# A change to a kernel

A Trainium2 kernel in Tile for eight cores. Each change is traced through the code before it is run; then its result is given, and at the end why.

## The inputs

From the reference program:

~~~python
D_MODEL = 1024
BATCH = 1
SEQ = 256
DEPTH = 2
GRID_W = 64
CTX_LEN = 256
N_HEADS = 8
N_KV_HEADS = 2
HEAD_DIM = 128
Q_PER_KV = N_HEADS // N_KV_HEADS
ROPE_THETA = 10000.0
Q_BLOCK = 128
GLA_HEADS = 4
GLA_DK = D_MODEL // 2 // GLA_HEADS
GLA_DV = D_MODEL // GLA_HEADS
GLA_RANK = 16
GLA_TAU = 16.0
GLA_CHUNK = 64
CONV_CH = D_MODEL
CONV_WIDTH = 31
D_FF = -(-8 * D_MODEL // (3 * 256)) * 256
ALPHA = (2.0 * DEPTH) ** 0.25
BETA = (8.0 * DEPTH) ** -0.25
NORM_EPS = 1e-6
ATT_Q = N_HEADS * HEAD_DIM
ATT_KV = N_KV_HEADS * HEAD_DIM
GLA_K = GLA_HEADS * GLA_DK
GLA_V = GLA_HEADS * GLA_DV
N_BRANCH = 3
MEM_SPLITS = (ATT_KV, ATT_KV, GLA_K, GLA_V, 2 * GLA_RANK)
REST_SPLITS = (ATT_Q, GLA_K, GLA_V, 2 * CONV_CH, N_BRANCH * D_MODEL)
MEM_COLS = sum(MEM_SPLITS)
IN_COLS = MEM_COLS + sum(REST_SPLITS)
kernel_name = 'hybrid_gla_conformer_gqa_diffusion_trunk'
_drawn_inputs = setup_float32
def setup_float32(seed: int = 0) -> dict:
    key = jax.random.key(0)
    ks = jax.random.split(key, 27)
    def nrm(i, shape, scale):
        return jax.random.normal(ks[i], shape, jnp.float32) * scale
    D = D_MODEL
    L = DEPTH
    return {
        'x': nrm(0, (BATCH, SEQ, D), 1.0),
        'c': nrm(1, (BATCH, D), 1.0),
        'ctx': nrm(2, (BATCH, CTX_LEN, D), 1.0),
        'c_ctx': nrm(3, (D,), 1.0),
        'w_ada': nrm(4, (L, D, 6 * D), 0.3 * D ** -0.5),
        'b_ada': nrm(5, (L, 6 * D), 0.02),
        'w_in': nrm(6, (L, D, IN_COLS), D ** -0.5),
        'q_norm': 1.0 + nrm(7, (L, HEAD_DIM), 0.02),
        'k_norm': 1.0 + nrm(8, (L, HEAD_DIM), 0.02),
        'w_att_o': nrm(9, (L, ATT_Q, D), ATT_Q ** -0.5),
        'gla_w_a2': nrm(10, (L, 2, GLA_RANK, GLA_K), GLA_RANK ** -0.5),
        'gla_b_a': nrm(11, (L, 2, GLA_K), 0.5),
        'gla_norm': 1.0 + nrm(12, (L, GLA_DV), 0.02),
        'w_gla_o': nrm(13, (L, GLA_V, D), GLA_V ** -0.5),
        'conv_w_dw': nrm(14, (L, CONV_WIDTH, 1, CONV_CH), CONV_WIDTH ** -0.5),
        'conv_b_dw': nrm(15, (L, CONV_CH), 0.02),
        'conv_ln_g': 1.0 + nrm(16, (L, CONV_CH), 0.02),
        'conv_ln_b': nrm(17, (L, CONV_CH), 0.02),
        'w_conv_o': nrm(18, (L, CONV_CH, D), CONV_CH ** -0.5),
        'w_out': nrm(19, (L, D, D), BETA * D ** -0.5),
        'ln1_g': 1.0 + nrm(20, (L, D), 0.02),
        'ln1_b': nrm(21, (L, D), 0.02),
        'w_ff_gate': nrm(22, (L, D, D_FF), D ** -0.5),
        'w_ff_up': nrm(23, (L, D, D_FF), D ** -0.5),
        'w_ff_down': nrm(24, (L, D_FF, D), BETA * D_FF ** -0.5),
        'ln2_g': 1.0 + nrm(25, (L, D), 0.02),
        'ln2_b': nrm(26, (L, D), 0.02),
    }
def setup_float32(seed=0):
    import zlib
    import numpy as np
    out = dict(_drawn_inputs(seed))
    spreads = {}
    factors = {'ctx': 8.0,
     'c_ctx': 8.0,
     'b_ada': 6.691,
     'q_norm': 8.0,
     'k_norm': 8.0,
     'w_att_o': 7.242,
     'gla_w_a2': 8.0,
     'gla_b_a': 8.0,
     'gla_norm': 28.108,
     'conv_b_dw': 8.0,
     'conv_ln_g': 29.324,
     'conv_ln_b': 28.357}
    for name, (base, spread) in spreads.items():
        noise = np.random.default_rng([zlib.crc32(name.encode()), seed]).standard_normal(out[name].shape)
        drawn = base * np.exp(spread * noise) if base else spread * noise
        out[name] = jnp.asarray(drawn.astype(out[name].dtype))
    for name, factor in factors.items():
        out[name] = (out[name] * factor).astype(out[name].dtype)
    return out
def setup_inputs():
    return {k: jnp.asarray(v).astype(jnp.bfloat16) for k, v in setup_float32(0).items()}
~~~

## The kernel

This version passes the check below. Parts that the changes do not touch are left out, as marked.

~~~python
import numpy as np
import ml_dtypes
import concourse.bass as bass
import concourse.tile as tile
from concourse import mybir
BF = mybir.dt.bfloat16
F32 = mybir.dt.float32
F16 = mybir.dt.float16
ACT = mybir.ActivationFunctionType
ALU = mybir.AluOpType
ALL8 = ("core_a", "core_b", "hbm")
GROUPS = [list(range(8))]
D = 1024
ALPHA = (2.0 * 2) ** 0.25
EPS = 1e-6
HD = 128
FF = 352
FT = [(0, 128), (128, 128), (256, 96)]
LNEXP = "natural_log_exp_and_others"
WARM_RS, WARM_AG = 8, 14
# ... lines 21 to 30 stand in the diff
        "x": (None, ALL8, None),
        "ctx": (None, ALL8, None),
        "w_att_o": (None, None, ALL8),
        "w_gla_o": (None, None, ALL8),
        "w_conv_o": (None, None, ALL8),
        "w_out": (None, ALL8, None),
        "w_ff_gate": (None, None, ALL8),
        "w_ff_up": (None, None, ALL8),
        "w_ff_down": (None, ALL8, None),
        "conv_w_dw": (None, None, None, ALL8),
        "conv_b_dw": (None, ALL8),
        "conv_ln_g": (None, ALL8),
        "conv_ln_b": (None, ALL8),
    }
def _tables():
    t = np.arange(128)[:, None]
    i = np.arange(128)[None, :]
# ... lines 48 to 53 left out
    for h in LEVELS:
        blk_t, blk_i = t // (2 * h), i // (2 * h)
        same = blk_t == blk_i
        rt, ri = (t // h) % 2 == 1, (i // h) % 2 == 1
        qf.append(same & ri & rt & (t <= i))
        qb.append(same & ~ri & ~rt & (t >= i))
# ... lines 60 to 65 left out
    for p in (0.0, 1.0):
        q = 1.0 - p
        parts = [np.concatenate([np.asarray(a, np.float32) for a in qf], 1), p * le,
# ... lines 69 to 83 left out
    tt = np.arange(256)
# ... lines 85 to 110 left out
def _emit(tc, nc, ins, out, cst, wts, act, tmp, psp):
    V, S, T = nc.vector, nc.scalar, nc.tensor
    nid = [0]
    def uid(s):
        nid[0] += 1
        return f"{s}_{nid[0]}"
    def ps(dt=F32, n=512):
        return psp.tile([128, n], dt, name=uid("ps"), tag="ps")
    def tt(shape, dt, tag, bufs=None):
        if bufs is None:
            size = int(np.prod(shape[1:])) * (4 if dt == F32 else 2)
            if 256 < size <= 1024:
                return tmp.tile(shape, dt, name=uid(tag), tag="t1k", bufs=10)
            if 1024 < size <= 2048:
                return tmp.tile(shape, dt, name=uid(tag), tag="t2k", bufs=8)
            bufs = 2
        return tmp.tile(shape, dt, name=uid(tag), tag=tag, bufs=bufs)
    def big(shape, dt, tag, bufs=1):
        return act.tile(shape, dt, name=uid(tag), tag=tag, bufs=bufs)
    dma, adma, pdma = nc.sync.dma_start, nc.scalar.dma_start, nc.gpsimd.dma_start
    pid = nc.sync.partition_id()
# ... lines 132 to 136 left out
    tabs, mask_np = _tables()
# ... lines 138 to 148 left out
    swap_t, ident = rope_t[:, 0:128], rope_t[:, 128:256]
# ... lines 150 to 162 left out
        dma(out=w[:], in_=ins["w_ada"][l, :, bass.ds(pid * 128 + m * 1024, 128)].rearrange("(k p) c -> p k c", p=128))
# ... lines 164 to 166 left out
    dma(out=brow0[:], in_=ins["b_ada"][0].rearrange("(m c) -> m c", m=6)[:, bass.ds(pid * 128, 128)])
    svrow = {}
    def load_small(l, q):
        r = cst.tile([70, 128], BF, name=f"svrow{l}")
        q(out=r[0:31, :], in_=ins["conv_w_dw"][l, :, 0, :])
        for n, nm in enumerate(("conv_b_dw", "conv_ln_g", "conv_ln_b", "q_norm", "k_norm")):
            q(out=r[31 + n:32 + n, :], in_=ins[nm][l:l + 1, :])
        q(out=r[36:38, :], in_=ins["gla_norm"][l].rearrange("(k p) -> k p", p=128))
        for n, nm in enumerate(("ln1_g", "ln1_b", "ln2_g", "ln2_b")):
            q(out=r[38 + 8 * n:46 + 8 * n, :], in_=ins[nm][l].rearrange("(k p) -> k p", p=128))
        svrow[l] = r
    ones_d = cst.tile([128, 128], BF, name="ones_d")
# ... lines 179 to 189 left out
    lnsc_t = cst.tile([128, 1], F32, name="lnsc_t")
# ... lines 191 to 197 left out
    def warm(n):
        p = psp.tile([128, 512], F32, name=uid("warm"), tag="pog", bufs=1)
        for _ in range(n):
            T.matmul(p[:], lhsT=ident, rhs=wrm[:], start=True, stop=True)
    OFF = {"a": (4640, 1, 128), "g": (5664, 1, 128), "q": (2080, 1, 128), "k": (0, 4, 128), "v": (256, 4, 128),
           "kg": (512, 2, 128), "qg": (3104, 2, 128), "r": (3616, 2, 256),
           "ga": (6688, 1, 128), "gg": (7712, 1, 128), "gc": (8736, 1, 128)}
    def load(l, nm):
        w_in = ins["w_in"]
        if nm in OFF:
            base, div, n = OFF[nm]
            w = wts.tile([128, 8, n], BF, name=f"w_{nm}{l}", tag="w_" + SHARE.get(nm, nm), bufs=1)
            gate(w[0:1, 0, 0:1])
            off = (pid if div == 1 else pid // div) * n + base
            dma(out=w[:], in_=w_in[l, :, bass.ds(off, n)].rearrange("(k p) c -> p k c", p=128))
        elif nm == "vg":
# ... lines 214 to 216 left out
            dma(out=w[:, :, 0:256], in_=w_in[l, :, bass.ds((pid // 2) * 256 + 1024, 256)].rearrange("(k p) c -> p k c", p=128))
            dma(out=w[:, :, 256:288], in_=w_in[l, :, 2048:2080].rearrange("(k p) c -> p k c", p=128))
        elif nm == "a2":
            w = wts.tile([33, 256], BF, name=f"w_a2{l}", tag="w_a2", bufs=1)
            V.memset(w[:], 0.0)
            for d in range(2):
                dma(out=w[16 * d:16 * d + 16, 128 * d:128 * d + 128], in_=ins["gla_w_a2"][l, d, :, bass.ds((pid // 2) * 128, 128)])
                dma(out=w[32:33, 128 * d:128 * d + 128], in_=ins["gla_b_a"][l, d:d + 1, bass.ds((pid // 2) * 128, 128)])
        elif nm in ("w_conv_o", "w_att_o", "w_gla_o"):
            w = wts.tile([128, 8, 128], BF, name=f"{nm}{l}", tag=nm, bufs=1)
            gate(w[0:1, 0, 0:1])
            dma(out=w[:], in_=ins[nm][l].rearrange("(k p) c -> p k c", p=128))
        elif nm == "out":
            w = wts.tile([128, 1024], BF, name=f"w_out{l}", tag="w_out", bufs=1)
            gate(w[0:1, 0:1])
            dma(out=w[:], in_=ins["w_out"][l])
        elif nm in ("w_ff_gate", "w_ff_up"):
            w = wts.tile([128, 8, FF], BF, name=f"{nm}{l}", tag=nm, bufs=1)
            gate(w[0:1, 0, 0:1])
            gate(w[0:1, 4, 0:1])
            src = ins[nm][l].rearrange("(k p) c -> p k c", p=128)
            dma(out=w[:, 0:4, :], in_=src[:, 0:4, :])
            dma(out=w[:, 4:8, :], in_=src[:, 4:8, :])
        elif nm == "dn":
            w = wts.tile([128, 3, 1024], BF, name=f"w_dn{l}", tag="w_dn", bufs=1)
            for n, (o, sz) in enumerate(FT):
                gate(w[0:1, n, 0:1])
                dma(out=w[0:sz, n, :], in_=ins["w_ff_down"][l, o:o + sz, :])
# ... lines 245 to 251 stand in the diff
    load(0, "g")
    load(0, "a")
    load(0, "k")
    gated[0] = True
    load_small(0, dma)
    cs_t = cst.tile([128, 1024], F16, name="cs_t")
    dma(out=cs_t[:], in_=cs_d[:])
    ones_f = cst.tile([16, 256], F32, name="ones_f")
    dma(out=ones_f[:], in_=nc.inline_tensor(_sel(), name="sel")[:])
    cos_t, sin_t = cs_t[:, 0:512], cs_t[:, 512:1024]
    p0 = ps(BF)
    T.transpose(p0[:, 0:16], crow[:], ident[0:16, 0:16])
    cT = cst.tile([128, 22], F32, name="cT")
    V.tensor_copy(cT[:, 0:16], p0[:, 0:16])
    def sigmoid(dst, src, shape, tag):
        e = tt(shape, F32, "sg_e" + tag)
        V.tensor_scalar(e[:], src, -40.0, None, op0=ALU.max)
        S.activation(e[:], e[:], ACT.Exp, scale=-1.0)
        S.activation(e[:], e[:], ACT.Ln, bias=1.0)
        S.activation(dst, e[:], ACT.Exp, scale=-1.0)
    def sigmoid_steps(dst, src, shape, tag):
        e = tt(shape, F32, "sg_e" + tag)
        V.tensor_scalar(e[:], src, -40.0, None, op0=ALU.max)
        yield
        S.activation(e[:], e[:], ACT.Exp, scale=-1.0)
        yield
        S.activation(e[:], e[:], ACT.Ln, bias=1.0)
        yield
        S.activation(dst, e[:], ACT.Exp, scale=-1.0)
# ... lines 281 to 285 left out
    xT = act.tile([128, 8, 64], BF, name="xT0")
# ... lines 287 to 293 left out
    def mods(items, nm, bias, cc=None, sem=None, rcv=None):
        n = len(items)
        pm = ps()
        for c, (l, m) in enumerate(items):
            for k in range(8):
                T.matmul(pm[:, 2 * c:2 * c + 2], lhsT=wada[l, m][:, k, :], rhs=cs[:, :, k], start=(k == 0), stop=(k == 7))
        snd = cst.tile([128, n, 2], F32, name=f"modsnd{nm}")
        for c, (l, m) in enumerate(items):
            V.tensor_scalar(snd[:, c, :], pm[:, 2 * c:2 * c + 2], bias[:, m:m + 1], 1.0 if m in (1, 4) else 0.0,
                            op0=ALU.add, op1=ALU.add)
        if cc is not None:
            inc = cc.remote_dma_broadcast_einops(rcv[:], snd[:], remote_sem=sem, repeat="R p m v -> S p R m v")
            cc.wait_inc(sem, inc, acquire=[rcv[:]])
            return rcv
        rcv = cst.tile([128, 8, n, 2], F32, name=f"modrcv{nm}")
        with tc.collective(replica_groups=GROUPS, shared_outs=[rcv[:]], sems=1) as cc:
            (sem,) = cc.sems
            inc = cc.remote_dma_broadcast_einops(rcv[:], snd[:], remote_sem=sem, repeat="R p m v -> S p R m v")
            cc.wait_inc(sem, inc, acquire=[rcv[:]])
        return rcv
    def bk(ap, n, t):
        return ap.unsqueeze(1).to_broadcast([128, n, t])
    def rstd_of(dst, src, sc=1.0):
        S.activation(dst, src, ACT.Ln, bias=eps_t[:], scale=sc)
        S.activation(dst, dst, ACT.Exp, scale=-0.5)
    def normalize0(z, nt):
        pm = ps()
        for k in range(8):
            T.matmul(pm[:, 0:nt], lhsT=ones_d[:], rhs=z[:, k, :], start=(k == 0), stop=(k == 7))
        xc = tt([128, 8, nt], F32, "ln_xc")
        V.tensor_tensor(xc[:], z, bk(pm[:, 0:nt], 8, nt), op=ALU.subtract)
        sq = tt([128, 8, nt], BF, "ln_sq")
        S.activation(sq[:], xc[:], ACT.Square)
        pv = ps()
        for k in range(8):
            T.matmul(pv[:, 0:nt], lhsT=ones_d[:], rhs=sq[:, k, :], start=(k == 0), stop=(k == 7))
        rs = tt([128, nt], F32, "ln_rs")
        rstd_of(rs[:], pv[:, 0:nt])
# ... lines 332 to 352 stand in the diff
    sv = []
    ident_h = cst.tile([128, 128], F16, name="ident_h")
    V.tensor_copy(ident_h[:], ident)
    al_hi = cst.tile([128, 128], F16, name="al_hi")
    V.tensor_scalar(al_hi[:], ident, float(np.float16(ALPHA)), None, op0=ALU.mult)
    al_lo = cst.tile([128, 128], F16, name="al_lo")
    V.tensor_scalar(al_lo[:], ident, float(np.float16(ALPHA - float(np.float16(ALPHA)))), None, op0=ALU.mult)
    def small_vecs(l):
        pt = ps(BF)
        T.transpose(pt[:, 0:70], svrow[l][:], ident[0:70, 0:70])
        s = cst.tile([128, 70], F32, name=f"sv{l}")
        V.tensor_copy(s[:], pt[:, 0:70])
        sv.append(s)
    diag = []
    def make_diag(l):
        d = cst.tile([128, 31, 128], BF, name=f"diag{l}", tag="diag", bufs=1)
# ... lines 369 to 382 stand in the diff
    small_vecs(0)
    make_diag(0)
    tab = cst.tile([128, TCOLS], BF, name="tab")
    mask = cst.tile([128, 1024], BF, name="mask")
    def load_tabs():
        gate(tab[0:1, 0:1])
        dma(out=tab[:], in_=tab_d[bass.ds(pid % 2, 1)].rearrange("o p c -> (o p) c"))
# ... lines 390 to 395 stand in the diff
        N = 256 * ns
# ... lines 397 to 419 stand in the diff
        gall = big([128, 8, 2, ns, 128], BF, "gall")
        prod = {}
        def conv(cc):
            pg = proj(w["g"], ns)
            yield
            sg = tt([128, N], BF, "c_sg")
            yield from sigmoid_steps(sg[:], pg[:, 0:N], [128, N], "n")
            pa = proj(w["a"], ns)
            yield
            V.tensor_tensor(ypad[:, 0:ns, 15:271], pa[:, 0:N].rearrange("p (s t) -> p s t", s=ns),
                            sg[:].rearrange("p (s t) -> p s t", s=ns), op=ALU.mult)
            yield 1
            pc = ps()
            for k in range(31):
                T.matmul(pc[:, 0:N].rearrange("p (s t) -> p s t", s=ns), lhsT=diag[l][:, k, :], rhs=ypad[:, 0:ns, k:k + 256],
                         start=(k == 0), stop=(k == 30))
                if k == 15:
                    yield 1
                elif k % 4 == 3:
                    yield
            yc = tt([128, N], BF, "c_y", bufs=1)
            S.activation(yc[:], pc[:, 0:N], ACT.Identity, bias=svl[:, 31:32])
            yield
            y2 = tt([128, N], BF, "c_y2")
            V.tensor_tensor(y2[:], yc[:], yc[:], op=ALU.mult)
            yield 1
            st = tt([2, N], F32, "c_st")
            p1 = ps()
            T.matmul(p1[0:2, 0:N], lhsT=ones_1[:, 0:2], rhs=yc[:], start=True, stop=False)
            T.matmul(p1[0:2, 0:N], lhsT=ones_1[:, 1:3], rhs=y2[:], start=False, stop=True)
            V.tensor_copy(st[:], p1[0:2, 0:N])
            inc = cc.remote_dma_broadcast_einops(stall[:], st[:], remote_sem=cc.sems[0], repeat="R c n -> S (R c) n")
            cc.wait_inc(cc.sems[0], inc, acquire=[stall[:]])
# ... lines 453 to 455 left out
            p2 = ps()
            T.matmul(p2[:, 0:N], lhsT=ones_f[:, 128:256], rhs=stall[:], start=True, stop=True)
            yield
            mu2 = tt([128, N], F32, "c_mu2")
            S.activation(mu2[:], p1[:, 0:N], ACT.Square)
            yield
            V.tensor_tensor(mu2[:], p2[:, 0:N], mu2[:], op=ALU.subtract)
            V.tensor_scalar(mu2[:], mu2[:], 0.0, None, op0=ALU.max)
            yield
            S.activation(mu2[:], mu2[:], ACT.Ln, bias=eps_t[:])
            xc = tt([128, N], F32, "c_xc")
            V.tensor_tensor(xc[:], yc[:], p1[:, 0:N], op=ALU.subtract)
            yield
            S.activation(mu2[:], mu2[:], ACT.Exp, scale=-0.5)
            yield
            V.scalar_tensor_tensor(xc[:], xc[:], svl[:, 32:33], mu2[:], op0=ALU.mult, op1=ALU.mult)
            e = tt([128, N], F32, "c_e")
            V.tensor_scalar(e[:], xc[:], svl[:, 33:34], -40.0, op0=ALU.add, op1=ALU.max)
            yield
            S.activation(e[:], e[:], ACT.Exp, scale=-1.0)
            yield
            S.activation(e[:], e[:], ACT.Ln, bias=1.0)
            yield
            S.activation(e[:], e[:], ACT.Exp, scale=-1.0)
            yield
            yo = tt([128, N], BF, "c_yo")
            V.scalar_tensor_tensor(yo[:], xc[:], svl[:, 33:34], e[:], op0=ALU.add, op1=ALU.mult)
            inc = cc.remote_dma_broadcast_einops(call[:], yo[:], remote_sem=cc.sems[1], repeat="R p n -> S p R n")
            cc.wait_inc(cc.sems[1], inc, acquire=[call[:]])
# ... lines 485 to 491 stand in the diff
                S.activation(sq[:], pq[:, 0:n], ACT.Square)
                heads[nm] = (n, pq, sq, nrm, bias)
                yield 1
            mid, rss = {}, {}
            for nm in ("k", "q"):
                n, pq, sq, nrm, bias = heads[nm]
                pss = ps()
                T.matmul(pss[:, 0:n], lhsT=ones_h[:], rhs=sq[:], start=True, stop=True)
                rss[nm] = pss, tt([128, n], F32, "at_rs")
            yield
            for nm in ("k", "q"):
                S.activation(rss[nm][1][:], rss[nm][0][:, 0:heads[nm][0]], ACT.Ln, bias=eps_t[:])
                yield
            for nm in ("k", "q"):
                n, pq, sq, nrm, bias = heads[nm]
                rs = rss[nm][1]
                S.activation(rs[:], rs[:], ACT.Exp, scale=-0.5, bias=bias)
                yield
                qs = tt([128, n], F16, "at_qs" + nm, bufs=1)
                V.scalar_tensor_tensor(qs[:], pq[:, 0:n], nrm, rs[:], op0=ALU.mult, op1=ALU.mult)
# ... lines 512 to 514 left out
            for nm in ("k", "q"):
                n, qs = heads[nm][0], mid[nm]
                psw = ps()
                T.matmul(psw[:, 0:n], lhsT=swap_t, rhs=qs[:], start=True, stop=True)
                t2 = tt([128, n], F16, "at_t2")
                V.tensor_tensor(t2[:], qs[:], cos_t[:, 0:n], op=ALU.mult)
# ... lines 521 to 538 left out
            for s in range(ns):
                kt = [0, 1, 2, 3] if s == 0 else [2, 3]
                k0, nk = 128 * kt[0], 128 * len(kt)
                sc = []
# ... lines 543 to 564 left out
            for s in range(ns):
                kt = [0, 1, 2, 3] if s == 0 else [2, 3]
                nk = 128 * len(kt)
                PT = tt([128, 4, 256], BF, "at_pt")
# ... lines 569 to 575 left out
                for a in range(2):
                    dst, src = PT[:, 0:len(kt), 128 * a:128 * a + 128], pts[a][:, 0:nk].rearrange("p (n c) -> p n c", c=128)
# ... lines 578 to 588 left out
                if s == ns - 1:
                    inc = cc.remote_dma_broadcast_einops(aall[:], oT[:], remote_sem=cc.sems[2], repeat="R p n -> S p R n")
                    cc.wait_inc(cc.sems[2], inc, acquire=[aall[:]])
                yield 1
        def gla(cc):
            vg = tt([128, 4, 256], BF, "gl_v", bufs=1)
            glr = tt([128, 4, 32], F16, "gl_lr")
            for j in range(4):
                off, s = (own32, oth32)[j % 2], j // 2
# ... lines 598 to 614 left out
            pzs, es = [], []
            for jj in range(2):
                pz = ps()
# ... lines 618 to 636 left out
            kg = tt([128, 2, 2, 128], F16, "gl_k", bufs=1)
# ... lines 638 to 643 left out
            qg = tt([128, ns, 128], F16, "gl_q", bufs=1)
# ... lines 645 to 752 left out
            M = 128 * ns
# ... lines 754 to 756 left out
            sq = tt([128, 2, M], BF, "gl_sq")
# ... lines 758 to 764 left out
            rs = tt([128, M], F32, "gl_rs")
# ... lines 766 to 769 left out
            inc = cc.remote_dma_broadcast_einops(gall[:], ogb[:].rearrange("p h (s t) -> p h s t", s=ns), remote_sem=cc.sems[3],
                                                 repeat="R p h s t -> S p R h s t")
            cc.wait_inc(cc.sems[3], inc, acquire=[gall[:]])
            yield 1
        def rgate():
            M = 128 * ns
# ... lines 776 to 780 left out
            yield from sigmoid_steps(sr[:].rearrange("p h n -> p (h n)"), pr[:, 0:2 * M], [128, 2 * M], "n")
            srb = tt([128, 2, M], BF, "gl_sr", bufs=1)
            for h in range(2):
                V.scalar_tensor_tensor(srb[:, h, :], pr[:, M * h:M * h + M], svl[:, 36 + h:37 + h], sr[:, h, :],
                                       op0=ALU.mult, op1=ALU.mult)
# ... lines 786 to 788 left out
        def mgate(nm):
            pgt = proj(w[nm], ns)
            yield
            sgm = tt([128, N], BF, "m_" + nm, bufs=1)
            yield from sigmoid_steps(sgm[:], pgt[:, 0:N], [128, N], "n")
            st_[nm] = sgm
            yield 1
        def oproj(nm, src, gnm, dst):
            py = ps()
            for k in range(8):
                if nm != "w_gla_o":
                    T.matmul(py[:, 0:N], lhsT=w[nm][:, k, :], rhs=src[:, k, :], start=(k == 0), stop=(k == 7))
                else:
                    g, h = k // 2, k % 2
                    T.matmul(py[:, 0:N].rearrange("p (s r t) -> p s r t", s=ns, r=2), lhsT=w[nm][:, k, :],
                             rhs=src[:, 2 * g:2 * g + 2, h, :, :].rearrange("p r s t -> p s r t"), start=(k == 0), stop=(k == 7))
            if "mm" not in st_:
                st_["mm"] = tt([128, N], BF, "m_mm", bufs=1)
                V.tensor_tensor(st_["mm"][:], py[:, 0:N], st_[gnm][:], op=ALU.mult)
                return
            t = tt([128, N], BF, "m_t")
# ... lines 810 to 815 stand in the diff
        with tc.collective(replica_groups=GROUPS, shared_outs=souts, sems=len(souts)) as cc:
# ... lines 817 to 829 stand in the diff
                    oproj("w_conv_o", call, "gc", None)
                elif stp == "oa":
                    oproj("w_att_o", aall, "ga", None)
                elif stp == "mods":
                    modt[0] = mods([(0, m) for m in range(2, 6)], "b", cT[:, 16:22], cc, cc.sems[4], modrcv)
                elif stp.startswith("L0:") or stp.startswith("L1:"):
                    loads(int(stp[1]), stp[3:].replace(",", " "))
                else:
                    raise ValueError(stp)
# ... lines 839 to 975 stand in the diff
    osb = big([32, 1024], BF, "aall")
    V.tensor_copy(osb[:], po[0:32, :])
    for half, tag in ((0, "hall2"), (1, "call")):
        oall = big([32, 8, 512], BF, tag)
        with tc.collective(replica_groups=GROUPS, shared_outs=[oall[:]], sems=1) as cc:
            (sem,) = cc.sems
            inc = cc.remote_dma_broadcast_einops(oall[:], osb[:, 512 * half:512 * half + 512], remote_sem=sem, repeat="R t c -> S t R c")
            cc.wait_inc(sem, inc, acquire=[oall[:]])
        dma(out=out[0, :, 512 * half:512 * half + 512].rearrange("(r t) c -> t r c", t=32), in_=oall[:])
~~~

## The check

Each version is built for the chip and then run in the instruction-level simulator with its race detector on. The run must end, and the outputs must be finite and agree with the reference within bounds. A version can fail by a data race, a semaphore race, a deadlock, NaN or inf, wrong values, a read of memory that it has not written, or a refusal by the build. The simulator fills memory that was never written with NaN and refuses most reads of bytes that still belong to an earlier tile. Tile gives a tile its slot at its first write; tiles of one tag take their slots in the order in which the code first writes them, while other ready work may be reordered; a deadlock over slots is found when the kernel is built. The race detector takes semaphore waits and drains, with what follows from them, as order. Queue order serves between TensorE's matmuls and transposes, except in the row-tile case below; on another engine it does not order a compute instruction's write after an earlier compute instruction's read, whatever the distance. It also counts as data races, when nothing orders them, two engines on one PSUM bank and 32-partition quadrant, reads included; two matmuls from different row tiles of one tiling mode into one bank and quadrant; and two Pool instructions in which different Q7 cores both read or both write the same 16 partitions, the cores being counted from each operand's start partition. A wait on an engine's compute instruction covers its earlier compute instructions. Most reads of SBUF or PSUM bytes last written under another tensor's name are refused, padding included.

## Change 1, to the kernel above

~~~diff
--- before.py
+++ after.py
@@ -21,10 +21,10 @@
 SHARE = {"qg": "q", "kg": "k", "gc": "a", "gg": "g", "ga": "v", "r": "vg"}
 LEVELS = [64, 32, 16, 8, 4, 2, 1]
 SCHED = [
-    "tok c a L0:gg,gc a L0:kg,qg g c+a tabs c+a g g L0:r a c g g L0:ga a+g c+g+a L0:w_conv_o,ada2 L0:ada3,ada4 g+a L0:ada5 "
-    "a L0:w_att_o,w_gla_o a+g a+g L0:out gc r g mods oc gg+g g L0:w_ff_gate ga g oa L0:w_ff_up,dn",
-    "tok c a L1:gg,gc a L1:kg,qg g c+a c+a g g L1:r a c g g L1:ga a+g c+g L1:w_conv_o,w_att_o a L1:w_gla_o a+g gc r "
-    "L1:out g oc gg+g L1:w_ff_gate ga g oa L1:w_ff_up,dn",
+    "c tok0 tok1 a L0:gg,gc a L0:kg,qg g c+a tabs c+a g g L0:r a c g g L0:ga a+g c+g+a L0:w_conv_o,ada2 L0:ada3,ada4 g+a L0:ada5 "
+    "a L0:w_att_o,w_gla_o a+g r a+g L0:out L1:small g g g gc g L0:w_ff_gate mods oc ga gg L0:w_ff_up,dn oa",
+    "p p+c tok0 a L1:gc,gg c g c gc a L1:qg,kg tok1 g+a g a c g g L1:r,ga a a+g c+g L1:w_conv_o,w_att_o a L1:w_gla_o a+g r "
+    "g g L1:out gg g L1:w_ff_gate oc ga L1:w_ff_up,dn oa",
 ]
 def input_shard_spec():
     return {
@@ -245,7 +245,9 @@
         W[l][nm] = w
     def loads(l, names):
         for nm in names.split():
-            if nm.startswith("ada"):
+            if nm == "small":
+                load_small(l, dma)
+            elif nm.startswith("ada"):
                 load_ada(l, int(nm[3:]))
             else:
                 load(l, nm)
@@ -332,21 +334,17 @@
         xn = tt([128, 8, nt], F16, "ln_xn")
         V.tensor_tensor(xn[:], xc[:], bk(rs[:], 8, nt), op=ALU.mult)
         return xn
-    def gather_h(h, ns):
-        ha = big([128, 8, 8, ns * 32], F16, "hall2" if ns == 2 else "htok")
-        with tc.collective(replica_groups=GROUPS, shared_outs=[ha[:]], sems=1) as cc:
-            (sem,) = cc.sems
-            inc = cc.remote_dma_broadcast_einops(ha[:], h[:], remote_sem=sem, repeat="R p k t -> S p R k t")
-            cc.wait_inc(sem, inc, acquire=[ha[:]])
-        return ha
-    def expand_mod(rcv, c, ns, tag):
-        e = tmp.tile([128, 8, 32 * ns], F16, name=uid(tag), tag=tag, bufs=1)
-        V.tensor_copy(e[:].rearrange("p k (s t) -> p k s t", s=ns), rcv[:, :, c, 0:ns].unsqueeze(3).to_broadcast([128, 8, ns, 32]))
+    def expand_mod(rcv, c, sq, tag):
+        e = tmp.tile([128, 8, 32], F16, name=uid(tag), tag=f"{tag}{sq}", bufs=1)
+        V.tensor_copy(e[:], rcv[:, :, c, sq:sq + 1].to_broadcast([128, 8, 32]))
         return e
-    def expand_vec(svl, c, ns, tag):
-        e = tmp.tile([128, 8, 32 * ns], F16, name=uid(tag), tag=tag, bufs=1)
-        V.tensor_copy(e[:], svl[:, c:c + 8].unsqueeze(2).to_broadcast([128, 8, 32 * ns]))
+    def expand_vec(svl, c, tag):
+        e = tmp.tile([128, 8, 32], F16, name=uid(tag), tag=tag, bufs=1)
+        V.tensor_copy(e[:], svl[:, c:c + 8].unsqueeze(2).to_broadcast([128, 8, 32]))
         return e
+    def hsend(cc, sem, dst, h):
+        inc = cc.remote_dma_broadcast_einops(dst, h, remote_sem=sem, repeat="R p k t -> S p R k t")
+        cc.wait_inc(sem, inc, acquire=[dst])
     mod0 = mods([(0, 0), (0, 1)], "a", cT[:, 16:22])
     loads(0, "q v")
     xn0 = normalize0(xT[:], 64)
@@ -369,14 +367,16 @@
         for k in range(31):
             V.tensor_scalar(d[:, k, :], ident, sv[l][:, k:k + 1], None, op0=ALU.mult)
         diag.append(d)
-    def send_h(xn, sc, sh, ns):
-        h = big([128, 8, ns * 32], F16, f"h{ns}")
-        V.tensor_tensor(xn[:], xn[:], sc, op=ALU.mult)
-        V.tensor_tensor(h[:], xn[:], sh, op=ALU.add)
-        return gather_h(h, ns)
-    sc0 = expand_mod(mod0, 1, 2, "e_sc")
-    sh0 = expand_mod(mod0, 0, 2, "e_sh")
-    hall = send_h(xn0, sc0[:], sh0[:], 2)
+    hall = big([128, 2, 8, 8, 32], F16, "hall2")
+    with tc.collective(replica_groups=GROUPS, shared_outs=[hall[:, 0], hall[:, 1]], sems=2) as cc:
+        for sq in range(2):
+            sc0 = expand_mod(mod0, 1, sq, "e_sc")
+            sh0 = expand_mod(mod0, 0, sq, "e_sh")
+            xs = xn0[:, :, 32 * sq:32 * sq + 32]
+            h = tt([128, 8, 32], F16, "h0")
+            V.tensor_tensor(h[:], xs, sc0[:], op=ALU.mult)
+            V.tensor_tensor(h[:], h[:], sh0[:], op=ALU.add)
+            hsend(cc, cc.sems[sq], hall[:, sq], h[:])
     loads(0, "vg a2")
     warm(8)
     b1 = cst.tile([128, 12], F32, name="b1")
@@ -390,6 +390,10 @@
         gate(mask[0:1, 0:1])
         dma(out=mask[:], in_=mask_d[:])
     modt = {}
+    xT = [xT[:, :, 0:32], xT[:, :, 32:64]]
+    def chain_gen(*gs):
+        for x in gs:
+            yield from x
     for l in range(2):
         last = l == 1
         ns = 1 if last else 2
@@ -397,23 +401,24 @@
         w = W[l]
         svl = sv[l]
         st_ = {}
-        def proj(wt, n_s, cols=None):
+        def proj(wt, n_s):
             p = ps()
-            pv = p[:, 0:256 * n_s].rearrange("p (s r t) -> p s r t", s=n_s, r=8)
+            for sq in range(n_s):
+                proj_seq(wt, sq, p[:, 256 * sq:256 * sq + 256])
+            return p
+        def proj_seq(wt, sq, dst):
             for k in range(8):
-                rhs = hall[:, :, k, 0:32 * n_s].rearrange("p r (s t) -> p s r t", s=n_s)
-                T.matmul(pv, lhsT=wt[:, k, :] if cols is None else wt[:, k, cols], rhs=rhs, start=(k == 0), stop=(k == 7))
-            return p
+                T.matmul(dst.rearrange("p (r t) -> p r t", r=8), lhsT=wt[:, k, :], rhs=hall[:, sq, :, k, :], start=(k == 0), stop=(k == 7))
         def proj_half(wt, n_s, off, dst, cols=None):
-            pv = dst.rearrange("p (s r t) -> p s r t", s=n_s, r=4)
-            for k in range(8):
-                rhs = hall[:, bass.ds(off, 4), k, 0:32 * n_s].rearrange("p r (s t) -> p s r t", s=n_s)
-                T.matmul(pv, lhsT=wt[:, k, :] if cols is None else wt[:, k, cols], rhs=rhs, start=(k == 0), stop=(k == 7))
+            for sq in range(n_s):
+                pv = dst[:, 128 * sq:128 * sq + 128].rearrange("p (r t) -> p r t", r=4)
+                for k in range(8):
+                    T.matmul(pv, lhsT=wt[:, k, :] if cols is None else wt[:, k, cols], rhs=hall[:, sq, bass.ds(off, 4), k, :],
+                             start=(k == 0), stop=(k == 7))
         htok = big([128, 8, 2, 256], F16, "htok")
-        def make_htok():
-            for k in range(8):
-                V.tensor_copy(htok[:, k, :, :].rearrange("p s (r t) -> p s r t", r=8),
-                              hall[:, :, k, :].rearrange("p r (s t) -> p s r t", s=2))
+        def make_htok(sq):
+            for kk in range(0, 8, 2):
+                V.tensor_copy(htok[:, kk:kk + 2, sq, :].rearrange("p k (r t) -> p r k t", r=8), hall[:, sq, :, kk:kk + 2, :])
         stall = big([16, N], F32, "hid")
         call = big([128, 8, N], BF, "call")
         aall = big([128, 8, N], BF, "aall")
@@ -485,7 +490,8 @@
             yield 1
         def attn(cc):
             heads = {}
-            for nm, n_s, nrm, bias in (("k", 2, svl[:, 35:36], 0.0), ("q", ns, svl[:, 34:35], lnsc_t[:])):
+            hd = (("k", 2, svl[:, 35:36], 0.0), ("q", ns, svl[:, 34:35], lnsc_t[:]))
+            for nm, n_s, nrm, bias in (hd if l == 0 else hd[::-1]):
                 n = 256 * n_s
                 pq = proj(w[nm], n_s)
                 sq = tt([128, n], BF, "at_sq")
@@ -810,6 +816,8 @@
             V.tensor_tensor(t[:], py[:, 0:N], st_[gnm][:], op=ALU.mult)
             V.tensor_tensor(st_["mm"][:] if dst is None else dst, t[:], st_["mm"][:], op=ALU.add)
         souts = [stall[:], call[:], aall[:], gall[:]]
+        if l == 1:
+            souts.append(hall[:, 1])
         if l == 0:
             modrcv = cst.tile([128, 8, 4, 2], F32, name="modrcvb")
             souts.append(modrcv[:])
@@ -817,13 +825,13 @@
             C, A_, Gn = conv(cc), attn(cc), gla(cc)
             steps = SCHED[l].split()
             for stp in steps:
-                if stp in ("c", "a", "g", "r", "gc", "ga", "gg") or "+" in stp:
-                    mkgen = {"c": lambda: C, "a": lambda: A_, "g": lambda: Gn, "r": rgate}
+                if stp in ("c", "a", "g", "r", "gc", "ga", "gg", "p") or "+" in stp:
+                    mkgen = {"c": lambda: C, "a": lambda: A_, "g": lambda: Gn, "r": rgate, "p": lambda: pend(cc)}
                     gens = [mkgen[x]() if x in mkgen else mgate(x) for x in stp.split("+")]
                     while gens:
                         gens = [x for x in gens if next(x, 1) != 1]
-                elif stp == "tok":
-                    make_htok()
+                elif stp in ("tok0", "tok1"):
+                    make_htok(int(stp[3]))
                 elif stp == "tabs":
                     load_tabs()
                 elif stp == "oc":
@@ -839,137 +847,195 @@
         mg = tt([128, N], BF, "m_m")
         oproj("w_gla_o", gall, "gg", mg[:])
         mt, base = (modt[0], -2) if l == 0 else (modt[1], 0)
-        def reduce_scatter(prods, x_old, gidx):
-            nt = 32 * ns
-            pzs = []
-            for hf in range(2):
-                pz = ps()
-                for n, al in enumerate((al_hi, al_lo)):
-                    T.matmul(pz[:, 0:4 * nt], lhsT=al[:], rhs=x_old[:, 4 * hf:4 * hf + 4, :], start=(n == 0), stop=False)
-                pzs.append(pz)
-            parts = [big([128, 8, 4, nt], BF, ("aall", "gall")[h]) for h in range(2)]
-            rcv = big([128, 2, 8, 4 * nt], BF, "call")
-            rcvs = [rcv[:, h] for h in range(2)]
-            with tc.collective(replica_groups=GROUPS, shared_outs=[rcvs[0], rcvs[1]], sems=2) as cc:
-                incs = []
-                for hf in range(2):
-                    part = parts[hf]
-                    for jj in range(4):
-                        j = 4 * hf + jj
-                        p = ps()
-                        lst = prods(j)
-                        for n, (a, b) in enumerate(lst):
-                            T.matmul(p[:, 0:N], lhsT=a, rhs=b, start=(n == 0), stop=(n == len(lst) - 1))
-                        for s in range(ns):
-                            g = mt[:, j, base + gidx, s:s + 1]
-                            dst = part[:, :, jj, 32 * s:32 * s + 32]
-                            src = p[:, 256 * s:256 * s + 256].rearrange("p (r t) -> p r t", r=8)
-                            if j % 2:
-                                S.activation(dst, src, ACT.Copy, scale=g)
-                            else:
-                                V.tensor_scalar(dst, src, g, None, op0=ALU.mult)
-                    incs.append(cc.remote_dma_broadcast_einops(rcvs[hf], part[:].rearrange("p r j t -> p r (j t)"),
-                                                               remote_sem=cc.sems[hf], rearrange="R p S e -> S p R e"))
-                for hf in range(2):
-                    cc.wait_inc(cc.sems[hf], incs[hf], acquire=[rcvs[hf]])
-            warm(WARM_RS)
-            for hf in range(2):
-                for r in range(8):
-                    T.matmul(pzs[hf][:, 0:4 * nt], lhsT=ident, rhs=rcvs[hf][:, r, :], start=False, stop=(r == 7))
-            return pzs
-        def stats(zb, sq, nt):
+        streams = range(ns)
+        def rs_send(cc, sem, rcv, part, prods, gidx, sq):
+            for j in range(8):
+                p = ps()
+                lst = prods(j)
+                for n, (a, b) in enumerate(lst):
+                    T.matmul(p[:, 0:256], lhsT=a, rhs=b, start=(n == 0), stop=(n == len(lst) - 1))
+                g = mt[:, j, base + gidx, sq:sq + 1]
+                dst, src = part[:, :, j, :], p[:, 0:256].rearrange("p (r t) -> p r t", r=8)
+                if j % 2:
+                    S.activation(dst, src, ACT.Copy, scale=g)
+                else:
+                    V.tensor_scalar(dst, src, g, None, op0=ALU.mult)
+                yield
+            inc = cc.remote_dma_broadcast_einops(rcv, part.rearrange("p r j t -> p r (j t)"), remote_sem=sem, rearrange="R p S e -> S p R e")
+            cc.wait_inc(sem, inc, acquire=[rcv])
+            yield 1
+        def stats(zb, sq):
             pm = ps()
             for k in range(8):
-                T.matmul(pm[:, 0:nt], lhsT=ones_d[:], rhs=zb[:, k, :], start=(k == 0), stop=(k == 7))
+                T.matmul(pm[:, 0:32], lhsT=ones_d[:], rhs=zb[:, k, :], start=(k == 0), stop=(k == 7))
             for k in range(8):
-                T.matmul(pm[:, nt:2 * nt], lhsT=ones_d[:], rhs=sq[:, k, :], start=(k == 0), stop=(k == 7))
-            mus = tt([128, nt], F32, "st_mu")
-            V.tensor_copy(mus[:], pm[:, 0:nt])
-            v = tt([128, nt], F32, "st_v")
+                T.matmul(pm[:, 32:64], lhsT=ones_d[:], rhs=sq[:, k, :], start=(k == 0), stop=(k == 7))
+            yield
+            mus = tt([128, 32], F32, "st_mu")
+            V.tensor_copy(mus[:], pm[:, 0:32])
+            v = tt([128, 32], F32, "st_v")
             V.tensor_tensor(v[:], mus[:], mus[:], op=ALU.mult)
-            V.tensor_tensor(v[:], pm[:, nt:2 * nt], v[:], op=ALU.subtract)
+            V.tensor_tensor(v[:], pm[:, 32:64], v[:], op=ALU.subtract)
             V.tensor_scalar(v[:], v[:], 0.0, None, op0=ALU.max)
+            yield
             rstd_of(v[:], v[:])
+            yield
             return mus, v
-        def post(pzs, eg, eb):
-            nt = 32 * ns
-            zv = [pz[:, 0:4 * nt].rearrange("p (k t) -> p k t", k=4) for pz in pzs]
-            zb = tt([128, 8, nt], BF, "po_zb")
-            sq = tt([128, 8, nt], BF, "po_sq")
-            S.copy(zb[:, 0:4, :], zv[0])
-            V.tensor_tensor(sq[:, 0:4, :], zb[:, 0:4, :], zb[:, 0:4, :], op=ALU.mult)
-            V.tensor_copy(zb[:, 4:8, :], zv[1])
-            V.tensor_tensor(sq[:, 4:8, :], zb[:, 4:8, :], zb[:, 4:8, :], op=ALU.mult)
-            mus, rs = stats(zb, sq, nt)
-            xc = tt([128, 8, nt], F32, "po_xc")
-            for hf in range(2):
-                V.tensor_tensor(xc[:, 4 * hf:4 * hf + 4, :], zv[hf], bk(mus[:], 4, nt), op=ALU.subtract)
-            xn = tt([128, 8, nt], F16, "po_xn")
-            V.tensor_tensor(xn[:], xc[:], bk(rs[:], 8, nt), op=ALU.mult)
+        def residual(rcv, x_old, eg, eb, res, sq_):
+            pz = ps()
+            for n, al in enumerate((al_hi, al_lo)):
+                T.matmul(pz[:, 0:256], lhsT=al[:], rhs=x_old, start=(n == 0), stop=False)
+            for r in range(8):
+                T.matmul(pz[:, 0:256], lhsT=ident, rhs=rcv[:, r, :], start=False, stop=(r == 7))
+            yield
+            zv = pz[:, 0:256].rearrange("p (k t) -> p k t", k=8)
+            zb = tt([128, 8, 32], BF, "po_zb")
+            S.copy(zb[:], zv)
+            yield
+            sq = tt([128, 8, 32], BF, "po_sq")
+            V.tensor_tensor(sq[:], zb[:], zb[:], op=ALU.mult)
+            yield
+            mus, rs = yield from stats(zb, sq)
+            xc = tt([128, 8, 32], F32, "po_xc")
+            V.tensor_tensor(xc[:], zv, bk(mus[:], 8, 32), op=ALU.subtract)
+            yield
+            xn = tt([128, 8, 32], F16, "po_xn")
+            V.tensor_tensor(xn[:], xc[:], bk(rs[:], 8, 32), op=ALU.mult)
             V.tensor_tensor(xn[:], xn[:], eg[:], op=ALU.mult)
-            xo = act.tile([128, 8, nt], F16, name=uid("xT"), tag="xT", bufs=2)
+            xo = act.tile([128, 8, 32], F16, name=uid("xT"), tag=f"xT{sq_}", bufs=2)
             V.tensor_tensor(xo[:], xn[:], eb[:], op=ALU.add)
-            return xo
-        def norm_mod(x1, esc, esh, n_s):
-            nt = 32 * n_s
-            sq = tt([128, 8, nt], BF, "nm_sq")
-            S.activation(sq[:], x1[:], ACT.Square)
-            mu, rs = stats(x1, sq, nt)
-            mh = tt([128, nt], F16, "nm_mu")
-            V.tensor_copy(mh[:], mu[:])
-            rh = tt([128, nt], F16, "nm_rs")
+            res[sq_] = xo
+            yield
+        def norm_mod(x1, esc, esh):
+            sq = tt([128, 8, 32], BF, "nm_sq")
+            V.tensor_tensor(sq[:], x1[:], x1[:], op=ALU.mult)
+            yield
+            mus, rs = yield from stats(x1, sq)
+            mh = tt([128, 32], F16, "nm_mu")
+            V.tensor_copy(mh[:], mus[:])
+            xn = tt([128, 8, 32], F16, "nm_x")
+            V.tensor_tensor(xn[:], x1[:], bk(mh[:], 8, 32), op=ALU.subtract)
+            rh = tt([128, 32], F16, "nm_rs")
             V.tensor_copy(rh[:], rs[:])
-            xn = tt([128, 8, nt], F16, "nm_x")
-            V.tensor_tensor(xn[:], x1[:], bk(mh[:], 8, nt), op=ALU.subtract)
-            V.tensor_tensor(xn[:], xn[:], bk(rh[:], 8, nt), op=ALU.mult)
-            return send_h(xn, esc[:], esh[:], n_s)
-        prs = reduce_scatter(lambda j: [(w["out"][:, 128 * j:128 * j + 128], mg[:])], xT[:, :, 0:32 * ns], 2)
-        eg = expand_vec(svl, 38, ns, "e_g")
-        eb = expand_vec(svl, 46, ns, "e_b")
-        esc = expand_mod(mt, base + 4, ns, "e_sc")
-        esh = expand_mod(mt, base + 3, ns, "e_sh")
-        x1 = post(prs, eg, eb)
-        h2 = norm_mod(x1, esc, esh, ns)
-        S.preload_act_table_set("silu_and_others")
-        warm(WARM_AG)
+            yield
+            V.tensor_tensor(xn[:], xn[:], bk(rh[:], 8, 32), op=ALU.mult)
+            yield
+            V.tensor_tensor(xn[:], xn[:], esc[:], op=ALU.mult)
+            h = tt([128, 8, 32], F16, "nm_h")
+            V.tensor_tensor(h[:], xn[:], esh[:], op=ALU.add)
+            yield
+            return h
+        def run(*gens):
+            gens = list(gens)
+            while gens:
+                gens = [x for x in gens if next(x, 2) != 2]
+        rs1 = big([128, 2, 8, 256], BF, "call")
+        part = big([128, 2, 8, 8, 32], BF, "htok")
+        with tc.collective(replica_groups=GROUPS, shared_outs=[rs1[:, sq] for sq in streams], sems=ns) as cc:
+            for sq in streams:
+                run(rs_send(cc, cc.sems[sq], rs1[:, sq], part[:, sq],
+                            lambda j: [(w["out"][:, 128 * j:128 * j + 128], mg[:, 256 * sq:256 * sq + 256])], 2, sq))
+        warm(WARM_RS)
+        x1, x2 = {}, {}
+        eg = expand_vec(svl, 38, "e_g")
+        eb = expand_vec(svl, 46, "e_b")
+        em = [(expand_mod(mt, base + 4, sq, "e_sc"), expand_mod(mt, base + 3, sq, "e_sh")) for sq in streams]
+        h2 = big([128, 2, 8, 8, 32], F16, "gall")
+        rs2 = big([128, 2, 8, 256], BF, "aall")
+        part2 = big([128, 2, 8, 8, 32], BF, "htok")
+        souts = [h2[:, sq] for sq in streams] + [rs2[:, sq] for sq in streams]
         if not last:
-            loads(1, "ada0 ada1 ada2 ada3 ada4 ada5")
-            load_small(1, dma)
-            brow = cst.tile([6, 128], BF, name="brow")
-            dma(out=brow[:], in_=ins["b_ada"][1].rearrange("(m c) -> m c", m=6)[:, bass.ds(pid * 128, 128)])
-        hid = big([128, 3, N], BF, "hid")
-        for n, (o, sz) in enumerate(FT):
-            pgu = []
-            for nm in ("w_ff_gate", "w_ff_up"):
-                p = ps()
-                for k in range(8):
-                    T.matmul(p[0:sz, 0:N].rearrange("p (s r t) -> p s r t", s=ns, r=8), lhsT=w[nm][:, k, o:o + sz],
-                             rhs=h2[:, :, k, :].rearrange("p r (s t) -> p s r t", s=ns), start=(k == 0), stop=(k == 7))
-                pgu.append(p)
-            sgf = tt([128, N], BF, "f_sg")
-            S.activation(sgf[0:sz, :], pgu[0][0:sz, 0:N], ACT.Silu)
-            V.tensor_tensor(hid[0:sz, n, :], sgf[0:sz, :], pgu[1][0:sz, 0:N], op=ALU.mult)
-        S.preload_act_table_set(LNEXP)
+            hall = big([128, 2, 8, 8, 32], F16, "hall2")
+            modrcv2 = cst.tile([128, 8, 6, 2], F32, name="modrcvc")
+            souts += [hall[:, 0], modrcv2[:]]
+        hid = big([128, 2, 3, 256], BF, "hid")
+        def ffn_in(sq):
+            for n, (o, sz) in enumerate(FT):
+                pgu = []
+                for nm in ("w_ff_gate", "w_ff_up"):
+                    p = ps()
+                    for k in range(8):
+                        T.matmul(p[0:sz, 0:256].rearrange("p (r t) -> p r t", r=8), lhsT=w[nm][:, k, o:o + sz],
+                                 rhs=h2[:, sq, :, k, :], start=(k == 0), stop=(k == 7))
+                    pgu.append(p)
+                    yield
+                sgf = tt([128, 256], BF, "f_sg")
+                if last:
+                    S.activation(sgf[0:sz, :], pgu[0][0:sz, 0:256], ACT.Silu)
+                    yield
+                    V.tensor_tensor(hid[0:sz, sq, n, :], sgf[0:sz, :], pgu[1][0:sz, 0:256], op=ALU.mult)
+                else:
+                    e = tt([128, 256], F32, "f_e")
+                    V.tensor_scalar(e[0:sz, :], pgu[0][0:sz, 0:256], -40.0, None, op0=ALU.max)
+                    yield
+                    S.activation(e[0:sz, :], e[0:sz, :], ACT.Exp, scale=-1.0)
+                    yield
+                    S.activation(e[0:sz, :], e[0:sz, :], ACT.Ln, bias=1.0)
+                    yield
+                    S.activation(e[0:sz, :], e[0:sz, :], ACT.Exp, scale=-1.0)
+                    yield
+                    V.tensor_tensor(sgf[0:sz, :], e[0:sz, :], pgu[0][0:sz, 0:256], op=ALU.mult)
+                    V.tensor_tensor(hid[0:sz, sq, n, :], sgf[0:sz, :], pgu[1][0:sz, 0:256], op=ALU.mult)
+                yield
+        def down(cc, sq):
+            return rs_send(cc, cc.sems[ns + sq], rs2[:, sq], part2[:, sq],
+                           lambda j: [(w["dn"][0:sz, n, 128 * j:128 * j + 128], hid[0:sz, sq, n, :]) for n, (o, sz) in enumerate(FT)], 5, sq)
+        def first(cc, sq):
+            yield from residual(rs1[:, sq], xT[sq], eg, eb, x1, sq)
+            h = yield from norm_mod(x1[sq], *em[sq])
+            hsend(cc, cc.sems[sq], h2[:, sq], h[:])
+        def second(sq, send, last=last):
+            yield from residual(rs2[:, sq], x1[sq][:], eg2, eb2, x2, sq)
+            yield 1
+            if not last:
+                h = yield from norm_mod(x2[sq], *em2[sq])
+                send(h)
+            yield 1
+        with tc.collective(replica_groups=GROUPS, shared_outs=souts, sems=len(souts)) as cc:
+            for sq in streams:
+                run(first(cc, sq))
+            if last:
+                S.preload_act_table_set("silu_and_others")
+            else:
+                loads(1, "ada0 ada1 ada2 ada3 ada4 ada5")
+                brow = cst.tile([6, 128], BF, name="brow")
+                dma(out=brow[:], in_=ins["b_ada"][1].rearrange("(m c) -> m c", m=6)[:, bass.ds(pid * 128, 128)])
+                small_vecs(1)
+                make_diag(1)
+            warm(WARM_AG)
+            run(ffn_in(0))
+            if last:
+                S.preload_act_table_set(LNEXP)
+            eg2 = expand_vec(svl, 54, "e_g")
+            eb2 = expand_vec(svl, 62, "e_b")
+            run(down(cc, 0))
+            if not last:
+                loads(1, "g a q")
+                pb = ps(BF)
+                T.transpose(pb[:, 0:6], brow[:], ident[0:6, 0:6])
+                V.tensor_copy(b1[:, 0:6], pb[:, 0:6])
+                modt[1] = mods([(1, m) for m in range(6)], "c", b1[:, 0:6], cc, cc.sems[5], modrcv2)
+                fin = ffn_in(1)
+                for _ in range(14):
+                    next(fin)
+                em2 = [(expand_mod(modrcv2, 1, sq, "e_sc"), expand_mod(modrcv2, 0, sq, "e_sh")) for sq in streams]
+                run(chain_gen(fin, down(cc, 1)), second(0, lambda h: hsend(cc, cc.sems[4], hall[:, 0], h[:])))
+            else:
+                run(second(0, None))
         if not last:
-            pb = ps(BF)
-            T.transpose(pb[:, 0:6], brow[:], ident[0:6, 0:6])
-            V.tensor_copy(b1[:, 0:6], pb[:, 0:6])
-            modt[1] = mods([(1, m) for m in range(6)], "c", b1[:, 0:6])
-        prs = reduce_scatter(lambda j: [(w["dn"][0:sz, n, 128 * j:128 * j + 128], hid[0:sz, n, :]) for n, (o, sz) in enumerate(FT)], x1[:], 5)
-        if not last:
-            loads(1, "g a k q")
-        eg = expand_vec(svl, 54, ns, "e_g")
-        eb = expand_vec(svl, 62, ns, "e_b")
-        if not last:
-            esc = expand_mod(modt[1], 1, 2, "e_sc")
-            esh = expand_mod(modt[1], 0, 2, "e_sh")
-        xT = post(prs, eg, eb)
-        if not last:
-            hall = norm_mod(xT, esc, esh, 2)
-            loads(1, "v vg a2")
-            small_vecs(1)
-            make_diag(1)
-            warm(WARM_AG)
+            loads(1, "k v vg a2")
+            hall_ = hall
+            def late(h):
+                hsend(late_cc[0], late_cc[0].sems[4], hall_[:, 1], h[:])
+            late_cc = [None]
+            pgen = second(1, late)
+            def pend(cc):
+                late_cc[0] = cc
+                return pgen
+            xT = [x2[0][:], None]
+            pend_x = x2
+        else:
+            xT = x2[0]
     po = ps(F16, 1024)
     for k in range(8):
         T.transpose(po[0:32, 128 * k:128 * k + 128], xT[:, k, :], ident_h[:])
~~~

### Trace

1. The diff, hunk by hunk.
 - SCHED: both step strings; new tokens `tok0`, `tok1`, `p`, `L1:small`.
 - `loads`: `small` calls `load_small(l, dma)`.
 - `gather_h` goes; `expand_mod` has per-sequence tags `e_sc0/1`, `e_sh0/1`, `expand_vec` is 32 wide, `hsend` is new.
 - Startup: `hall` is [128,2,8,8,32] in tag `hall2`, one collective, two semaphores.
 - `xT` becomes a list; `chain_gen` is new.
 - `proj`, `proj_seq`, `proj_half`, `make_htok(sq)` index `hall[:, sq]`.
 - `attn`: q before k in layer 1.
 - `souts` gains `hall[:, 1]` in layer 1; `p` dispatches `pend(cc)`.
 - Tail: `rs_send`, `residual`, `norm_mod`, `ffn_in`, `first`, `second`, on `call`, `htok`, `gall`, `aall`, `hid`, `xT0/1`; two collectives, the first with `ns` semaphores, the second with 6 or 2.

2. Do the schedules still exhaust each generator? Layer 0 `c`: old c, c+a, c+a, c, c+g+a = 5; new 5. `a`: old 11, new 11. `g`: old ends g, gg+g, g, g for 14; new ends r, a+g, g g g, gc, g, also 14. Layer 1 `c`: old 5; new p+c, c, c, c, c+g = 5. `a`: old 8; new a, a, g+a, a, a, a+g, a, a+g = 8. `g`: old 1, 3, 5, a+g 6, c+g 7, a+g 8, g 9, gg+g 10, g 11; new g, g+a, g, g g, a+g, c+g, a+g, g g, g = 11. The counts agree, so no broadcast is lost. `gc` precedes `oc`, `ga` precedes `oa`, and `gg` is made before the final `oproj("w_gla_o", ...)`, in both layers.

3. Weights that share a tag. Layer 1 loads gc and gg after `p+c`, whose conv segment holds both `proj(w["g"], ns)` and `proj(w["a"], ns)`. It loads qg and kg after two `a` steps, which emit the q and then the k projection. `ga` shares v's slot and is now loaded after four `a` steps, not five. If the v projection came later, the ga DMA would wait on a release by instructions that do not need ga; w_v and w_ga are different tiles, so no wrong bytes follow.

4. The layout of `hall`. `hsend` with "R p k t -> S p R k t" fills [128, R=8, k=8, t=32] of `hall[:, sq]`. `proj_seq` reads `hall[:, sq, :, k, :]`, [128,8,32], against `dst.rearrange("p (r t) -> p r t", r=8)`, 256 columns. `make_htok` at kk=0, 2, 4, 6 writes [128,8,2,32] from `hall[:, sq, :, kk:kk + 2, :]`, the same order r, k, t. The htok layout [128,8,2,256] is kept for its left-out readers.

5. PSUM. `proj` puts sequence 0 in columns 0:256 and sequence 1 in 256:512 of one bank. The second `start` clears the whole bank's has_written bits, but not data, by the Trainium skill's page on PSUM. Group 0 has finished by then, as `proj_seq` runs all eight k first. `stats` has the same sequential shape, 0:32 then 32:64. `residual` accumulates 2 + 8 matmuls into pz with no other group in that bank.

6. Which bytes are read when layer 1 starts? `hall[:, 0]` is sent by `second(0, ...)` on `cc.sems[4]`. `hall[:, 1]` is sent by `late` through `pgen`. The step `p` runs to `yield 1` after residual; `p+c` continues each generator until both return 1, so `send(h)` is emitted there. Conv uses ns=1, so only sequence 0. `tok0` reads sequence 0. The next `a` is q because of `hd[::-1]`, sequence 0 only; k, with n_s=2, comes in the second `a`, after the send and its `wait_inc(..., acquire=[dst])`. These reads close.

7. One `g` step precedes `tok1` in layer 1. `gla` starts with `for j in range(4): off, s = ..., j // 2`; j=2, 3 give s=1. If the first segment covers j=2 from htok, it reads bytes that hold part2. Where its `yield 1` stands lies in lines 598 to 614, which are left out; `tok1` stands just before the next `g+a`. The same holds for the v projection in lines 521 to 538. This is not provable from the print and stays a risk.

8. Does `pgen` see the right names? It is created in layer 0 and resumed in layer 1. `rs2`, `x1`, `x2`, `eg2`, `eb2`, `residual`, `norm_mod` are rebound only after layer 1's main collective, and `em2` not at all; `last=last` is fixed at definition as False. `hall_` and `late_cc` are set. `residual(rs2[:, 1], x1[1][:], ...)` thus takes layer 0's tiles.

9. Slots across that delay. rs2 sits in tag `aall`, one slot, and layer 1's aall is in `souts` before `p` reads rs2. Is there a cycle? aall needs rs2's release, which needs the residual matmuls. Those need rs2's arrival, awaited in the previous collective, plus x1; none needs aall or the new collective's readiness. The late send needs readiness, which comes after the residual. The chain is acyclic. eg2 and `em2[1]` are read before layer 1 writes e_g again, and layer 1 never writes e_sc1.

10. The other tags: part and part2 take 2*8*8*32*2 = 8192 bytes, as does htok; rs1, rs2, h2 and hall are 8192 in call, aall, gall, hall2. hid is 2*3*256*2 = 3072, the old size. part2 is written after part's send; h2 after the last `oproj`. xT0 has two buffers: x1, x2, then layer 1's x1 reuses the first, whose last reader `second(0)` is earlier; x2 of layer 1 reuses the slot read by `first`. Expanded vectors are halved, so space does not grow there.

11. Semaphores. Layer 0 tail: h2 0, 1; rs2 `ns + sq` = 2, 3; hall 4; modrcv2 5; six outs. Layer 1 tail: h2 0, rs2 1; two outs. Layer 1 main: four plus `hall[:, 1]` at 4. Each gets one send and one wait. Waits removed with `gather_h` and `reduce_scatter` are replaced by the `wait_inc` in `hsend` and `rs_send`.

12. Interleaving. `ffn_in` in layer 0 has 2 + 5 = 7 yields per n, 21 in all; `range(14)` finishes n=0 and 1. While pz lives, the other generator takes about six steps, each with at most one PSUM tile soon consumed. Live t1k tiles there (zb, sq, xc, xn, e, sgf) stay under 10. Layer 1 holds q's PSUM over c, g, c, gc, beside pc and one temporary; no reader of q's tile is needed by those steps.

13. Values. `e` becomes sigmoid(max(g, -40)), then times g and times up: silu(g) * up, finite as exp(40) fits. zv splits pz by all eight k, matching "(j t)". `modt[1]` is [128,8,6,2] with base 0; gates 2 and 5 and indices 3 and 4 fit. sv[1] and diag 1 are built in layer 0's tail, svrow[1] loaded by `L1:small`. Row parts 96:128 of hid at n=2 are never read, since `0:sz` bounds the operand.

14. Weighing. No printed line yields a fault. The riskiest new access is the read of `hall[:, 1]` in layer 1, closed by `acquire=[dst]` in `hsend`, emitted at `p+c` before k's projection. The unseen first `g` segment against `tok1` is the main doubt, with a slot cycle behind it. The forecast is a pass.

Verdict before the run: it passes the check (chance of passing: 75 in 100).

### Result

The version was refused by the build.

~~~text
AssertionError: In a pool, same tags must have the same bufs, align_bytes and offset, but bufs 2 != 1 or align_bytes 32 != 32 or offset None != None for xT0
~~~

## Trying a fix

The message says that tag `xT0` was requested with two values of `bufs`, 2 and 1. The alignment (32 and 32) and the offset (None and None) agree. Startup makes `xT = act.tile([128, 8, 64], BF, name="xT0")` with no tag or bufs, so its tag falls back to the name `xT0` and its count to the pool's, likely 1. The changed `residual` builds `tag=f"xT{sq_}", bufs=2`; for sequence 0 that is also `xT0` in `act`. The old tag `xT` was distinct, so the new suffix sets the clash off. The residual outputs need per-sequence tags that no other `act` tile bears. Renaming them there keeps two buffers and leaves the startup tile alone. The other numbered tags, `e_sc0/1` and `e_sh0/1`, match no printed tile name.

~~~diff
--- before.py
+++ after.py
@@ -903,5 +903,5 @@
             V.tensor_tensor(xn[:], xc[:], bk(rs[:], 8, 32), op=ALU.mult)
             V.tensor_tensor(xn[:], xn[:], eg[:], op=ALU.mult)
-            xo = act.tile([128, 8, 32], F16, name=uid("xT"), tag=f"xT{sq_}", bufs=2)
+            xo = act.tile([128, 8, 32], F16, name=uid("xT"), tag=f"xres{sq_}", bufs=2)
             V.tensor_tensor(xo[:], xn[:], eb[:], op=ALU.add)
             res[sq_] = xo
~~~

The tags `xres0` and `xres1` match no printed name, so the refusal should go. They take 4 * 512 = 2048 bytes per partition, as the old `xT` did with 2 * 1024, beside the unchanged startup tile. The build stopped before scheduling, so other faults may be hidden: a slot cycle over `aall`, whose old tile rs2 is read inside layer 1's collective, or a first `g` segment that needs sequence 1 before `tok1`. A pass is somewhat more likely than not. Chance of passing: 62 in 100.

The patched version passed the check.

The pass confirms that the tag clash was the fault and that the forecast's slot cycle and early read of sequence 1 raise nothing in the check; the patched version was not run on a chip. The patch cures the fault. It changes one tag string, adds no order and gives up no part of the change: both sequences keep two buffers. Giving the startup tile a tag of its own would have served too.

## Why change 1 failed

The deciding rule is the one in the build's message: within a pool, tiles that bear one tag must agree in their buffer count, alignment and offset. A tile made without a tag is not outside that rule, because it goes under a default tag taken from its name, and the message shows that name as the tag. Before the change, `post` wrote `tag="xT"`, a string that differs from the startup tile's name, so the two were never compared.

On a chip. The build refuses this version, so no program exists and nothing reaches a chip.

The trace in hindsight. Step 10 went wrong. It says "xT0 has two buffers: x1, x2, then layer 1's x1 reuses the first", and so takes the tag to be new and owned by `residual` alone. It expanded the format string but did not compare the result with the tiles already in `act`. Step 1 also lists `xT0/1` among the buffers without noticing the earlier holder.

The slot order that step 10 gives fits the tag `xres0` of the patched version. Step 7's doubt about the first `g` segment against `tok1` is no fault that the check reports: the patched version keeps that order and passes. Step 9's "awaited in the previous collective" is wrong about where the wait stands: `cc.wait_inc` there only declares the count, and for sequence 1 it is the residual's read of rs2, inside layer 1's collective, that waits for it. The step's chain stays acyclic. Step 14's "No printed line yields a fault" is false, since the startup tile and the new tile are both printed, and its forecast of a pass fails with it.

To carry over. When a change builds a tag from a format string, expand it for each value and compare it with every tag in that pool, counting untagged tiles under their default tag, and check that `bufs`, alignment and offset agree.
